# A change to a kernel

A Trainium2 kernel in Tile for eight cores. Each change is traced through the code before it is run; then its result is given, and at the end why.

## The inputs

From the reference program:

~~~python
D_MODEL = 1024
BATCH = 1
SEQ = 256
DEPTH = 2
GRID_W = 64
CTX_LEN = 256
HEAD_DIM = 64
N_HEADS_A = 8
N_KV_A = 2
N_HEADS_B = 8
N_KV_B = 2
G_A = N_HEADS_A // N_KV_A
G_B = N_HEADS_B // N_KV_B
QA = N_HEADS_A * HEAD_DIM
KVA = N_KV_A * HEAD_DIM
QB = N_HEADS_B * HEAD_DIM
KVB = N_KV_B * HEAD_DIM
IN_PROJ_WIDTH = QA + 2 * KVA + QB + 2 * KVB
IN_SPLITS = (QA, QA + KVA, QA + 2 * KVA, QA + 2 * KVA + QB, QA + 2 * KVA + QB + KVB)
MIX_OUT_WIDTH = QA + QB
WINDOW = 128
Q_BLOCK = 128
ROPE_THETA = 10000.0
ATTN_SCALE = HEAD_DIM ** -0.5
CONV_WIDTH = 3
D_FF = 2816
N_EXPERTS = 8
TOP_K = 2
D_FF_EXPERT = 3584
N_ADA = 6
EPS = 1e-6
N_ATTN_LAYERS = (DEPTH + 1) // 2
N_CONV_LAYERS = DEPTH // 2
kernel_name = 'hybrid_dit_gqa_window_shortconv_moe'
_drawn_inputs = setup_float32
def setup_float32(seed: int = 0) -> dict:
    key = jax.random.key(0)
    ks = jax.random.split(key, 25)
    f32 = jnp.float32
    D = D_MODEL
    NE, NO = N_ATTN_LAYERS, N_CONV_LAYERS
    def nrm(k, shape, scale):
        return jax.random.normal(k, shape, f32) * scale
    return {
        'x': nrm(ks[0], (BATCH, SEQ, D), 1.0),
        'c': nrm(ks[1], (BATCH, D), 1.0),
        'ctx': nrm(ks[2], (BATCH, CTX_LEN, D), 1.0),
        'c_ctx': nrm(ks[3], (D,), 1.0),
        'ada_w': nrm(ks[4], (DEPTH, D, N_ADA * D), 0.5 * D ** -0.5),
        'ada_b': nrm(ks[5], (DEPTH, N_ADA * D), 0.01),
        'norm1_g': 1.0 + nrm(ks[6], (DEPTH, D), 0.05),
        'norm2_g': 1.0 + nrm(ks[7], (DEPTH, D), 0.05),
        'attn_w_in': nrm(ks[8], (NE, D, IN_PROJ_WIDTH), D ** -0.5),
        'attn_w_out': nrm(ks[9], (NE, MIX_OUT_WIDTH, D), MIX_OUT_WIDTH ** -0.5),
        'qnorm_a': 1.0 + nrm(ks[10], (NE, HEAD_DIM), 0.05),
        'knorm_a': 1.0 + nrm(ks[11], (NE, HEAD_DIM), 0.05),
        'qnorm_b': 1.0 + nrm(ks[12], (NE, HEAD_DIM), 0.05),
        'knorm_b': 1.0 + nrm(ks[13], (NE, HEAD_DIM), 0.05),
        'sink_b': nrm(ks[14], (NE, N_HEADS_B), 0.5),
        'ffn_w_gate': nrm(ks[15], (NE, D, D_FF), D ** -0.5),
        'ffn_w_up': nrm(ks[16], (NE, D, D_FF), D ** -0.5),
        'ffn_w_down': nrm(ks[17], (NE, D_FF, D), D_FF ** -0.5),
        'conv_w_in': nrm(ks[18], (NO, D, 3 * D), D ** -0.5),
        'conv_w': nrm(ks[19], (NO, CONV_WIDTH, D), CONV_WIDTH ** -0.5),
        'conv_w_out': nrm(ks[20], (NO, D, D), D ** -0.5),
        'router_w': nrm(ks[21], (NO, D, N_EXPERTS), D ** -0.5),
        'moe_w_gate': nrm(ks[22], (NO, N_EXPERTS, D, D_FF_EXPERT), D ** -0.5),
        'moe_w_up': nrm(ks[23], (NO, N_EXPERTS, D, D_FF_EXPERT), D ** -0.5),
        'moe_w_down': nrm(ks[24], (NO, N_EXPERTS, D_FF_EXPERT, D), D_FF_EXPERT ** -0.5),
    }
def setup_float32(seed=0):
    import zlib
    import numpy as np
    out = dict(_drawn_inputs(seed))
    spreads = {}
    factors = {'qnorm_a': 8.0, 'knorm_a': 8.0, 'qnorm_b': 8.0, 'knorm_b': 8.0, 'sink_b': 8.0}
    for name, (base, spread) in spreads.items():
        noise = np.random.default_rng([zlib.crc32(name.encode()), seed]).standard_normal(out[name].shape)
        drawn = base * np.exp(spread * noise) if base else spread * noise
        out[name] = jnp.asarray(drawn.astype(out[name].dtype))
    for name, factor in factors.items():
        out[name] = (out[name] * factor).astype(out[name].dtype)
    return out
def setup_inputs():
    return {k: jnp.asarray(v).astype(jnp.bfloat16) for k, v in setup_float32(0).items()}
~~~

## The kernel

This version passes the check below.

~~~python
import numpy as np
from concourse import mybir
import concourse.bass as bass
S8 = ("core_a", "core_b", "hbm")
BF = mybir.dt.bfloat16
F32 = mybir.dt.float32
I32 = mybir.dt.int32
ACTF = mybir.ActivationFunctionType
OP = mybir.AluOpType
AX = mybir.AxisListType
G8 = [list(range(8))]
EPS = 1e-6
NEG = -1.0e30
FT = [(0, 128), (128, 128), (256, 96)]
def input_shard_spec():
    return {
        "c": (None, S8),
        "c_ctx": (S8,),
        "ada_w": (None, S8, None),
        "attn_w_out": (None, None, S8),
        "ffn_w_gate": (None, None, S8),
        "ffn_w_up": (None, None, S8),
        "ffn_w_down": (None, S8, None),
        "conv_w": (None, None, S8),
        "conv_w_out": (None, None, S8),
        "router_w": (None, S8, None),
        "moe_w_gate": (None, S8, None, None),
        "moe_w_up": (None, S8, None, None),
        "moe_w_down": (None, S8, None, None),
    }
def rope_tables():
    half = 32
    inv = (10000.0 ** (-np.arange(0, half, 2, dtype=np.float32) / half)).astype(np.float32)
    tab = np.zeros((128, 2, 68), np.float32)
    for p in range(128):
        d = p % 64
        i = d // 2
        sgn = -1.0 if d % 2 == 0 else 1.0
        if i < 16:
            a = (np.arange(4, dtype=np.float32) * inv[i]).astype(np.float32)
            tab[p, 0, 0:4] = np.cos(a)
            tab[p, 1, 0:4] = sgn * np.sin(a)
        else:
            a = (np.arange(64, dtype=np.float32) * inv[i - 16]).astype(np.float32)
            tab[p, 0, 4:68] = np.cos(a)
            tab[p, 1, 4:68] = sgn * np.sin(a)
    return np.ascontiguousarray(tab.reshape(128, 136))
def const_bf():
    import ml_dtypes
    i = np.arange(128)
    ident = np.eye(128, dtype=np.float32)
    tri = (i[:, None] < i[None, :]).astype(np.float32)
    bd = (i[:, None] // 64 == i[None, :] // 64).astype(np.float32)
    return np.concatenate([ident, tri, bd], axis=1).astype(ml_dtypes.bfloat16)
def const_masks():
    import ml_dtypes
    i = np.arange(128)
    le = np.where(i[None, :] <= i[:, None], 0.0, NEG)
    ge = np.where(i[None, :] >= i[:, None], 0.0, NEG)
    b = np.concatenate([le, ge], axis=1)
    return np.concatenate([np.zeros_like(b), b], axis=0).astype(ml_dtypes.bfloat16)
def const_flags():
    f = np.zeros((2, 128, 4), np.float32)
    f[0, :, 0] = 1.0
    f[0, :, 2] = NEG
    f[1, :, 1] = 1.0
    return f.reshape(256, 4)
def kernel(tc, ins, outs):
    nc = tc.nc
    V, S, P, T, Y = nc.vector, nc.scalar, nc.gpsimd, nc.tensor, nc.sync
    out = outs[0]
    def gather(dst, src, pattern="R p f -> S p R f", kind="repeat"):
        with tc.collective(replica_groups=G8, shared_outs=[dst], sems=1) as cc:
            (recv,) = cc.sems
            inc = cc.remote_dma_broadcast_einops(dst, src, remote_sem=recv, **{kind: pattern})
            cc.wait_inc(recv, inc, acquire=[dst])
    def after(inst, gate):
        tc.add_manual_dep(inst.ins, gate.ins.name, mybir.DependencyInfo(mybir.DependencyClass.Sync, mybir.DependencyReason.DATA), reason="phase")
    def load(out, in_, gate=None, eng=Y):
        i = eng.dma_start(out=out, in_=in_)
        if gate is not None:
            after(i, gate)
        return i
    rope_d = nc.inline_tensor(rope_tables(), name="rope_tab")
    cbf_d = nc.inline_tensor(const_bf(), name="const_bf")
    msk_d = nc.inline_tensor(const_masks(), name="const_msk")
    flg_d = nc.inline_tensor(const_flags(), name="const_flg")
    with tc.sbuf_pool(name="big", bufs=1) as bigp, tc.sbuf_pool(name="sb", bufs=1) as pool, tc.psum_pool(name="ps", bufs=7) as pp, tc.psum_pool(name="pw", bufs=1) as pw, tc.manual_schedule(engines={mybir.EngineType.PE, mybir.EngineType.Activation, mybir.EngineType.DVE, mybir.EngineType.SP}):
        def big(shape, dt, name, kb):
            return bigp.tile(shape, dt, name=name, offset=int(kb * 1024))
        def rcv(shape=(128, 8, 256), dt=BF, name="rcv"):
            small = shape[2] < 64
            return pool.tile(list(shape), dt, name=name, tag="rcs" if small else "rcv", bufs=2)
        def snd():
            return pool.tile([128, 8, 256], BF, name="snd", tag="snd", bufs=2)
        def sb(shape, dt, name, **kw):
            return pool.tile(shape, dt, name=name, **kw)
        def bank(dt=F32):
            return pp.tile([128, 512 if dt == F32 else 1024], dt, name="bank", tag="bank")
        wgv = ins["moe_w_gate"][0, 0].rearrange("(k p) f -> p k f", p=128)
        wuv = ins["moe_w_up"][0, 0].rearrange("(k p) f -> p k f", p=128)
        wdv = ins["moe_w_down"][0, 0].rearrange("(f p) d -> p f d", p=128)
        SLOTS = [0, 1, 2, 3, 4, 13, 14, 15, 16, 17, 12, 11, 8, 9, 10, 5, 6, 7, 0, 1, 2]
        chunks = {}
        halves = [0]
        def stream(n, gate=None):
            for _ in range(n):
                g, sub = divmod(halves[0], 6)
                half, kind = divmod(sub, 3) if g < 6 else ((0, 0), (0, 1), (1, 0), (1, 1), (0, 2), (1, 2))[sub]
                i = 3 * g + kind
                halves[0] += 1
                if not half:
                    chunks[i] = big([128, 4, 1024] if kind == 2 else [128, 8, 512], BF, "wch%d" % i, 8 * SLOTS[i])
                w = chunks[i]
                if kind == 2:
                    step = 1 if halves[0] == 42 else 2
                    for f in range(2 * half, 2 * half + 2, step):
                        load(w[:, f:f + step], wdv[:, 4 * g + f:4 * g + f + step, :], gate)
                else:
                    o = g * 512 + half * 256
                    load(w[:, :, half * 256:half * 256 + 256], (wgv, wuv)[kind][:, :, o:o + 256], gate)
        c2 = sb([128, 2], BF, "c2")
        ada = [big([128, 6144], BF, "ada0", 64), big([128, 6144], BF, "ada1", 76)]
        cbf = sb([128, 384], BF, "cbf")
        xx = big([128, 4, 1024], BF, "xx", 88)
        vecs = sb([128, 128], BF, "vecs")
        win = big([128, 8, 320], BF, "win", 112)
        w3 = ins["attn_w_in"][0].rearrange("(k p) n -> p k n", p=128)
        pv = V.partition_id()
        load(c2[:, 0:1], ins["c"][0, :].rearrange("(p o) -> p o", o=1))
        load(c2[:, 1:2], ins["c_ctx"][:].rearrange("(p o) -> p o", o=1), eng=S)
        S.preload_act_table_set("natural_log_exp_and_others")
        load(ada[0][:, 0:2048], ins["ada_w"][0, :, 0:2048])
        for t in range(2):
            load(xx[:, 2 + t, :], ins["x"][0, t * 128:(t + 1) * 128, :])
        pid = Y.partition_id()
        isb = pid // 4
        kvo = (pid // 2) * 64 + isb * 640
        load(vecs[0:96, :], ins["ada_b"][:, :].rearrange("l (g p) -> (l g) p", p=128))
        load(vecs[96:112, :], ins["norm1_g"][:, :].rearrange("l (g p) -> (l g) p", p=128))
        load(vecs[112:128, :], ins["norm2_g"][:, :].rearrange("l (g p) -> (l g) p", p=128))
        ec = sb([128, 2], F32, "ec")
        S.activation(ec[:], c2[:], ACTF.Exp, scale=-1.0)
        load(cbf[:], cbf_d[:, :], eng=S)
        ident, tri, bdiag = [cbf[:, i * 128:(i + 1) * 128] for i in range(3)]
        zer = sb([128, 512], BF, "zer")
        P.memset(zer[:], 0.0)
        epsc = sb([128, 1], F32, "epsc")
        P.memset(epsc[:], EPS)
        ones = sb([128, 128], BF, "ones")
        P.memset(ones[:], 1.0)
        onesf = sb([128, 128], F32, "onesf")
        P.memset(onesf[:], 1.0)
        mhalf = sb([128, 2], F32, "mhalf")
        P.memset(mhalf[:], -0.5)
        iota1 = sb([128, 256], BF, "iota1")
        P.iota(iota1[:], pattern=[[1, 256]], base=1, channel_multiplier=0, allow_small_or_imprecise_dtypes=True)
        wb = pw.tile([128, 512], F32, name="wb")
        def warm(n):
            for _ in range(n):
                T.matmul(wb[:, 128:512], zer[:, 0:128], zer[:, 0:384], start=True, stop=True)
        V.tensor_scalar(ec[:], ec[:], 1.0, None, op0=OP.add)
        V.reciprocal(ec[:], ec[:])
        sc2 = sb([128, 2], BF, "sc2")
        V.tensor_tensor(sc2[:], c2[:], ec[:], op=OP.mult)
        sc2p = sb([128, 40], BF, "sc2p")
        P.memset(sc2p[:], 0.0)
        V.tensor_copy(sc2p[:, 0:1], sc2[:, 0:1])
        e1s = sb([128, 32], F32, "e1s")
        warm(6)
        for g in range(16):
            T.matmul(wb[:, 2 * g:2 * g + 2], ada[0][:, g * 128:(g + 1) * 128], sc2[:], start=True, stop=True)
        g1 = V.tensor_copy(e1s[:], wb[:, 0:32])
        e1r = rcv((128, 8, 32), F32, name="e1r")
        gather(e1r[:], e1s[:])
        identf = sb([128, 128], F32, "identf")
        tpv = bank(BF)
        warm(5)
        T.transpose(tpv[:, 0:128], vecs[:], ident)
        warm(7)
        load(win[:, :, 0:128], w3[:, :, bass.ds(pid * 128 + isb * 256, 128)], g1)
        load(xx[:, 0:2, :], ins["ctx"][0].rearrange("(t p) d -> p t d", p=128), g1)
        load(win[:, :, 128:192], w3[:, :, bass.ds(kvo + 512, 64)], g1)
        load(win[:, :, 256:320], w3[:, :, bass.ds(kvo + 640, 64)], g1)
        ropec = sb([128, 2, 68], F32, "ropec")
        load(ropec[:], rope_d[:, :].rearrange("p (t a) -> p t a", t=2), g1)
        nv = sb([4, 2, 64], BF, "nv")
        for i, n in enumerate(("qnorm_a", "qnorm_b", "knorm_a", "knorm_b")):
            load(nv[i:i + 1], ins[n][0:1, :].unsqueeze(1).to_broadcast([1, 2, 64]), g1)
        flg = sb([128, 4], F32, "flg")
        load(flg[:], flg_d[bass.ds(isb * 128, 128), :], g1)
        load(ada[0][:, 2048:4096], ins["ada_w"][0, :, 2048:4096], g1)
        load(ada[0][:, 4096:6144], ins["ada_w"][0, :, 4096:6144], g1)
        sink = sb([128, 2], BF, "sink")
        load(sink[:], ins["sink_b"][0:1, bass.ds((pid % 4) * 2, 2)].to_broadcast([128, 2]), g1)
        msk = sb([128, 2, 128], BF, "msk")
        load(msk[:], msk_d[bass.ds(isb * 128, 128), :].rearrange("p (a f) -> p a f", a=2), g1)
        wo = sb([128, 8, 128], BF, "wo")
        load(wo[:], ins["attn_w_out"][0].rearrange("(r p) n -> p r n", p=128), g1)
        cw3 = sb([3, 128], BF, "cw3")
        load(cw3[:], ins["conv_w"][0], g1)
        rw = sb([128, 8], BF, "rw")
        load(rw[:], ins["router_w"][0], g1)
        load(ada[1][:, 0:3072], ins["ada_w"][1, :, 0:3072], g1)
        load(ada[1][:, 3072:6144], ins["ada_w"][1, :, 3072:6144], g1)
        junk = big([128, 2, 1024], BF, "junk", 132)
        ssx = sb([128, 4], F32, "ssx")
        hT = big([128, 8, 512], BF, "hT", 104)
        rs = sb([128, 4], F32, "rs")
        dgx = big([128, 4, 128], BF, "dgx", 99)
        vT = sb([128, 128], F32, "vT")
        m0 = sb([128, 16, 2], F32, "m0")
        A0 = sb([128, 8, 2], F32, "A0")
        def stats(h):
            sl = slice(2 * h, 2 * h + 2)
            V.scalar_tensor_tensor(junk[:, 1], xx[:, 2 * h, :], 1.0, xx[:, 2 * h, :], op0=OP.mult, op1=OP.mult, accum_out=ssx[:, 2 * h:2 * h + 1])
            S.activation(junk[:, 0], xx[:, 2 * h + 1, :], ACTF.Square, accum_out=ssx[:, 2 * h + 1:2 * h + 2])
            S.activation(rs[:, sl], ssx[:, sl], ACTF.Ln, scale=1.0 / 1024, bias=epsc[:])
            S.activation(rs[:, sl], rs[:, sl], ACTF.Exp, scale=-0.5)
        def diags(h):
            for t in (2 * h, 2 * h + 1):
                V.tensor_scalar(dgx[:, t], ident, rs[:, t:t + 1], None, op0=OP.mult)
        def transp(h):
            tps = [bank() for _ in range(4)]
            for k in range(8):
                for t in range(2):
                    o = (k % 2) * 256 + t * 128
                    T.matmul(tps[k // 2][:, o:o + 128], xx[:, 2 * h + t, k * 128:(k + 1) * 128], dgx[:, 2 * h + t], start=True, stop=True)
            return tps
        def modulate(h, tps):
            j = 1 - h
            for k in range(8):
                src = tps[k // 2][:, (k % 2) * 256:(k % 2) * 256 + 256]
                dst = hT[:, k, 256 * h:256 * h + 256]
                if (k // 2) % 2:
                    S.activation(dst, src, ACTF.Identity, scale=A0[:, k, j:j + 1], bias=m0[:, k, j:j + 1])
                else:
                    V.tensor_scalar(dst, src, A0[:, k, j:j + 1], m0[:, k, j:j + 1], op0=OP.mult, op1=OP.add)
        stats(1)
        S.copy(identf[:], ident)
        V.tensor_copy(vT[:], tpv[:, 0:128])
        V.tensor_reduce(m0[:], e1r[:].rearrange("p r c -> p c r"), axis=AX.X, op=OP.add)
        V.tensor_tensor(m0[:], m0[:], vT[:, 0:16].unsqueeze(2).to_broadcast([128, 16, 2]), op=OP.add)
        diags(1)
        V.scalar_tensor_tensor(A0[:], m0[:, 8:16, :], 1.0, vT[:, 96:104].unsqueeze(2).to_broadcast([128, 8, 2]), op0=OP.add, op1=OP.mult)
        tps1 = transp(1)
        modulate(1, tps1)
        stats(0)
        nvs = sb([4, 128], BF, "nvs")
        nv2 = nv[:].rearrange("p h (i two) -> p (h i) two", two=2)
        nvs2 = nvs[:].rearrange("p (i two) -> p i two", two=2)
        for e in range(2):
            P.tensor_copy(nvs2[:, :, e], nv2[:, :, 1 - e])
        wsw = big([128, 8, 256], BF, "wsw", 140)
        w5 = win[:, :, 0:256].rearrange("p k (i two) -> p k i two", two=2)
        ws5 = wsw[:].rearrange("p k (i two) -> p k i two", two=2)
        for e in range(2):
            P.tensor_copy(ws5[:, :, 0:64, e], w5[:, :, 0:64, 1 - e])
        P.tensor_copy(win[:, :, 192:256], win[:, :, 128:192])
        for e in range(2):
            P.tensor_copy(ws5[:, :, 64:128, e], w5[:, :, 64:128, 1 - e])
        pa, pk, pc = bank(), bank(), bank()
        psq, psqw, pskw = pa[:, 0:256], pa[:, 256:512], pc[:, 0:256]
        psv = pc[:, 256:512]
        for k in range(8):
            T.matmul(psq, win[:, k, 0:128], hT[:, k, 256:512], start=(k == 0), stop=(k == 7))
        for k in range(8):
            T.matmul(psqw, wsw[:, k, 0:128], hT[:, k, 256:512], start=(k == 0), stop=(k == 7))
        sq = big([128, 3, 256], BF, "sq", 125)
        rn = big([128, 3, 256], F32, "rn", 126.5)
        tt = big([128, 4, 256], F32, "tt", 121)
        S.activation(sq[:, 0], psq, ACTF.Square)
        diags(0)
        cosT = big([128, 256], F32, "cosT", 117)
        sinT = big([128, 256], F32, "sinT", 118)
        for j, dst in enumerate((cosT, sinT)):
            P.tensor_tensor(dst[:].rearrange("p (r c) -> p r c", r=4), ropec[:, j, 0:4].unsqueeze(2).to_broadcast([128, 4, 64]),
                            ropec[:, j, 4:68].unsqueeze(1).to_broadcast([128, 4, 64]), op=OP.add)
        for k in range(8):
            T.matmul(pk[:, 256:512], win[:, k, 128:256], hT[:, k, 256:512], start=(k == 0), stop=(k == 7))
        tps0 = transp(0)
        for k in range(8):
            T.matmul(pskw, wsw[:, k, 128:256], hT[:, k, 256:512], start=(k == 0), stop=(k == 7))
        tpg = wb[:].bitcast(BF)
        T.transpose(tpg[:, 128:132], nv[:].rearrange("p h d -> p (h d)"), ident[0:4, 0:4])
        T.transpose(tpg[:, 132:136], nvs[:], ident[0:4, 0:4])
        for t in (2, 3):
            for k in range(8):
                T.matmul(psv[:, t * 64:t * 64 + 64], hT[:, k, t * 128:(t + 1) * 128], win[:, k, 256:320], start=(k == 0), stop=(k == 7))
        S.activation(sq[:, 1], pk[:, 256:512], ACTF.Square)
        modulate(0, tps0)
        gc = sb([128, 8], F32, "gc")
        V.tensor_copy(gc[:], tpg[:, 128:136])
        gsel = sb([128, 4], F32, "gsel")
        gc2 = gc[:].rearrange("p (x ab) -> p x ab", ab=2)
        V.tensor_scalar(gsel[:], gc2[:, :, 0], flg[:, 0:1], None, op0=OP.mult)
        V.scalar_tensor_tensor(gsel[:], gc2[:, :, 1], flg[:, 1:2], gsel[:], op0=OP.mult, op1=OP.add)
        pst = bank()
        T.matmul(pst[:, 0:256], bdiag, sq[:, 0], start=True, stop=True)
        T.matmul(pst[:, 256:512], bdiag, sq[:, 1], start=True, stop=True)
        V.scalar_tensor_tensor(tt[:, 0], psq, gsel[:, 0:1], cosT[:], op0=OP.mult, op1=OP.mult)
        V.scalar_tensor_tensor(tt[:, 1], psqw, gsel[:, 2:3], sinT[:], op0=OP.mult, op1=OP.mult)
        V.scalar_tensor_tensor(tt[:, 2], pk[:, 256:512], gsel[:, 1:2], cosT[:], op0=OP.mult, op1=OP.mult)
        V.scalar_tensor_tensor(tt[:, 3], pskw, gsel[:, 3:4], sinT[:], op0=OP.mult, op1=OP.mult)
        P.tensor_tensor(tt[:, 0], tt[:, 0], tt[:, 1], op=OP.add)
        V.tensor_tensor(tt[:, 2], tt[:, 2], tt[:, 3], op=OP.add)
        S.activation(rn[:, 0:2].rearrange("p a q -> p (a q)"), pst[:], ACTF.Ln, scale=1.0 / 64, bias=epsc[:])
        S.activation(rn[:, 0:2], rn[:, 0:2], ACTF.Exp, scale=-0.5)
        s8 = sb([128, 2], F32, "s8")
        V.tensor_scalar(s8[:], sink[:], flg[:, 1:2], flg[:, 2:3], op0=OP.mult, op1=OP.add)
        V.tensor_scalar(s8[:], s8[:], -1.0, None, op0=OP.mult)
        pkc = bank()
        for k in range(8):
            T.matmul(pkc[:, 0:256], win[:, k, 128:256], hT[:, k, 0:256], start=(k == 0), stop=(k == 7))
        S.activation(sq[:, 2], pkc[:, 0:256], ACTF.Square)
        for t in (0, 1):
            for k in range(8):
                T.matmul(psv[:, t * 64:t * 64 + 64], hT[:, k, t * 128:(t + 1) * 128], win[:, k, 256:320], start=(k == 0), stop=(k == 7))
        T.matmul(pst[:, 0:256], bdiag, sq[:, 2], start=True, stop=True)
        S.activation(rn[:, 2], pst[:, 0:256], ACTF.Ln, scale=1.0 / 64, bias=epsc[:])
        S.activation(rn[:, 2], rn[:, 2], ACTF.Exp, scale=-0.5)
        qT = big([128, 256], F32, "qT", 129.5)
        kT = big([128, 512], F32, "kT", 97)
        V.tensor_tensor(qT[:], tt[:, 0], rn[:, 0], op=OP.mult)
        V.tensor_tensor(kT[:, 256:512], tt[:, 2], rn[:, 1], op=OP.mult)
        V.scalar_tensor_tensor(kT[:, 0:256], pkc[:, 0:256], gsel[:, 1:2], rn[:, 2], op0=OP.mult, op1=OP.mult)
        vv = big([128, 4, 64], BF, "vv", 130.5)
        S.copy(vv[:].rearrange("p t d -> p (t d)"), psv)
        e1bs = sb([128, 32], F32, "e1bs")
        for g in range(16, 48):
            T.matmul(wb[:, g - 16:g + 24], ada[0][:, g * 128:(g + 1) * 128], sc2p[:], start=True, stop=True)
        gb = V.tensor_copy(e1bs[:], wb[:, 0:32])
        e1br = rcv((128, 8, 32), F32, name="e1br")
        gather(e1br[:], e1bs[:])
        wgu = big([128, 8, 704], BF, "wgu", 40)
        load(wgu[:, :, 0:352], ins["ffn_w_gate"][0].rearrange("(k p) n -> p k n", p=128), gb)
        load(wgu[:, :, 352:704], ins["ffn_w_up"][0].rearrange("(k p) n -> p k n", p=128), gb)
        mx = sb([128, 4], F32, "mx")
        pr = big([128, 4, 512], BF, "pr", 136)
        skb = big([128, 4, 64], F32, "skb", 131)
        rd = big([128, 256], F32, "rd", 132)
        pT = big([128, 4, 4, 128], BF, "pT", 100)
        sps = []
        for qt in range(2):
            two = [bank(), bank()]
            sps.extend(two)
            kt = 3 - qt
            for h in range(2):
                hp = slice(64 * h, 64 * h + 64)
                T.matmul(two[h][:], qT[hp, qt * 128:(qt + 1) * 128], kT[hp, :], start=True, stop=False)
            for h in range(2):
                T.matmul(two[h][:, kt * 128:(kt + 1) * 128], ident, msk[:, qt], start=False, stop=True)
        tpp = [bank(BF) for _ in range(3)]
        skd = sb([128, 4], F32, "skd")
        def u_max(u):
            c = slice(u, u + 1)
            g = V.reduce_max(mx[:, c], sps[u][:], axis=AX.X)
            V.scalar_tensor_tensor(mx[:, c], mx[:, c], -0.125, s8[:, u % 2:u % 2 + 1], op0=OP.mult, op1=OP.min)
            return g
        def u_exp(u):
            S.activation(pr[:, u], sps[u][:], ACTF.Exp, scale=0.125, bias=mx[:, u:u + 1])
        def q_sink(qt):
            sl = slice(2 * qt, 2 * qt + 2)
            S.activation(skd[:, sl], skd[:, sl], ACTF.Exp)
            P.tensor_copy(skb[:, sl], skd[:, sl].unsqueeze(2).to_broadcast([128, 2, 64]))
        def q_sub(qt):
            sl = slice(2 * qt, 2 * qt + 2)
            V.tensor_tensor(skd[:, sl], mx[:, sl], s8[:], op=OP.subtract)
        def u_tr(u):
            for kt in range(4):
                o = (u == 1) * 512 + kt * 128
                T.transpose(tpp[max(u - 1, 0)][:, o:o + 128], pr[:, u, kt * 128:(kt + 1) * 128], ident)
        def u_ev(u, copy, lo=0, hi=512):
            o = (u == 1) * 512
            copy(pT[:, u].rearrange("p k q -> p (k q)")[:, lo:hi], tpp[max(u - 1, 0)][:, o + lo:o + hi])
        def q_den0(qt):
            for h in range(2):
                T.matmul(pd[qt][64 * h:64 * h + 64, 0:128], skb[:, 2 * qt + h], identf[:], start=True, stop=False)
        def q_den(qt):
            for kt in range(4):
                for h in range(2):
                    T.matmul(pd[qt][64 * h:64 * h + 64, 0:128], ones[:, 0:64], pT[:, 2 * qt + h, kt, :], start=False, stop=(kt == 3))
        def q_pv(qt):
            for kt in range(4):
                for h in range(2):
                    T.matmul(po[64 * h:64 * h + 64, qt * 128:qt * 128 + 128], vv[:, kt, :], pT[:, 2 * qt + h, kt, :], start=(kt == 0), stop=(kt == 3))
        def q_rec(qt):
            qs = slice(qt * 128, qt * 128 + 128)
            S.activation(rd[:, qs], pd[qt][:, 0:128], ACTF.Ln)
            S.activation(rd[:, qs], rd[:, qs], ACTF.Exp, scale=-1.0)
        e1cs = sb([128, 48], F32, "e1cs")
        def e1c(lo, hi):
            for g in range(lo, hi):
                T.matmul(wb[:, g:g + 40], ada[1][:, g * 128:(g + 1) * 128], sc2p[:], start=True, stop=True)
        e1c(0, 24)
        stream(2, u_max(0))
        u_exp(0)
        u_max(1)
        u_tr(0)
        u_exp(1)
        e1c(24, 48)
        q_sub(0)
        u_max(2)
        u_tr(1)
        q_sink(0)
        u_exp(2)
        u_max(3)
        u_tr(2)
        u_exp(3)
        u_ev(0, V.tensor_copy)
        q_sub(1)
        u_ev(1, V.tensor_copy)
        po, pd = bank(), [bank(), bank()]
        q_den0(0)
        u_tr(3)
        q_sink(1)
        u_ev(2, V.tensor_copy)
        q_den(0)
        q_pv(0)
        u_ev(3, V.tensor_copy)
        q_rec(0)
        q_den0(1)
        q_den(1)
        q_pv(1)
        q_rec(1)
        S.preload_act_table_set("silu_and_others")
        e2s = pool.tile([128, 256], BF, name="e2s", tag="h1")
        mods = sb([128, 80], F32, "mods")
        m3 = mods[:].rearrange("p (j k) -> p j k", k=8)
        own = sb([128, 10], F32, "own")
        V.tensor_reduce(mods[:, 0:32], e1br[:].rearrange("p r c -> p c r"), axis=AX.X, op=OP.add)
        V.tensor_copy(e1cs[:], wb[:, 0:48])
        V.tensor_tensor(mods[:, 0:32], mods[:, 0:32], vT[:, 16:48], op=OP.add)
        xown = pool.tile([128, 2, 128], BF, name="xown", tag="h2")
        V.tensor_copy(xown[:], xx[:, 2:4, bass.ds(pv * 128, 128)])
        Bf = sb([128, 8, 32], BF, "Bf")
        P.memset(Bf[:], 0.0)
        V.tensor_copy(Bf[:, :, 0], m3[:, 1, :])
        for qt in range(2):
            qs = slice(qt * 128, qt * 128 + 128)
            ge2 = V.tensor_tensor(e2s[:, qs], po[:, qs], rd[:, qs], op=OP.mult)
        e2r = rcv(name="e2r")
        e1cr = rcv((128, 8, 48), F32, name="e1cr")
        with tc.collective(replica_groups=G8, shared_outs=[e2r[:], e1cr[:]], sems=2) as cc:
            inc = [cc.remote_dma_broadcast_einops(d, x, remote_sem=cc.sems[i], repeat="R p f -> S p R f") for i, (d, x) in enumerate(((e2r[:], e2s[:]), (e1cr[:], e1cs[:])))]
            cc.wait_inc(cc.sems[0], inc[0], acquire=[e2r[:]])
            cc.wait_inc(cc.sems[1], inc[1], acquire=[e1cr[:]])
        stream(1, ge2)
        V.tensor_copy(own[:, 0:4].unsqueeze(2), m3[:, 0:4, bass.ds(pv, 1)])
        vown = sb([128, 4], F32, "vown")
        V.tensor_copy(vown[:].unsqueeze(2), vT[:, 96:128].rearrange("p (j k) -> p j k", k=8)[:, :, bass.ds(pv, 1)])
        Afo = sb([128, 1], F32, "Afo")
        V.scalar_tensor_tensor(Afo[:], own[:, 2:3], 1.0, vown[:, 2:3], op0=OP.add, op1=OP.mult)
        xoT = sb([128, 256], BF, "xoT")
        warm(2)
        tp = bank(BF)
        for t in range(2):
            T.transpose(tp[:, t * 128:(t + 1) * 128], xown[:, t, :], ident)
        V.tensor_copy(xoT[:], tp[:, 0:256])
        T.transpose(tpg[:, 136:139], cw3[:], ident[0:3, 0:3])
        cw = sb([128, 3], F32, "cw")
        V.tensor_copy(cw[:], tpg[:, 136:139])
        dgw = sb([128, 3, 128], BF, "dgw")
        for j in range(3):
            V.tensor_scalar(dgw[:, j], ident, cw[:, j:j + 1], None, op0=OP.mult)
        bf6 = sb([128, 6], F32, "bf6")
        pbf = bank()
        for j in range(2):
            for i, (o, n) in enumerate(FT):
                for k in range(8):
                    T.matmul(pbf[0:n, 96 * j + 32 * i:96 * j + 32 * i + 32], wgu[:, k, 352 * j + o:352 * j + o + n], Bf[:, k, :], start=(k == 0), stop=(k == 7))
        for i, (o, n) in enumerate(FT):
            V.tensor_copy(bf6[0:n, i:6:3], pbf[0:n, 32 * i:192:96])
        warm(5)
        def residual(pm, gain, base, scale, name):
            xT = sb([128, 256], F32, "x" + name)
            V.scalar_tensor_tensor(xT[:], pm[:, 0:256], gain, base[:], op0=OP.mult, op1=OP.add)
            es = sb([128, 256], BF, "es" + name)
            ss = sb([128, 2], F32, "ss" + name)
            sqx = pool.tile([128, 256], BF, name="sqx", tag="sqx", bufs=2)
            g = V.tensor_scalar(es[:], xT[:], scale, None, op0=OP.mult)
            S.activation(sqx[:], xT[:], ACTF.Square)
            pl = bank()
            warm(4)
            for t in range(2):
                T.matmul(pl[:, t:t + 1], sqx[:, t * 128:(t + 1) * 128], ones[:, 0:1], start=True, stop=True)
            V.tensor_copy(ss[:], pl[:, 0:2])
            er = rcv(name="er" + name)
            sr = rcv((128, 8, 2), F32, name="sr" + name)
            with tc.collective(replica_groups=G8, shared_outs=[er[:], sr[:]], sems=2) as cc:
                inc = [cc.remote_dma_broadcast_einops(d[:], x[:], remote_sem=cc.sems[i], repeat="R p f -> S p R f") for i, (d, x) in enumerate(((er, es), (sr, ss)))]
                cc.wait_inc(cc.sems[0], inc[0], acquire=[er[:]])
                cc.wait_inc(cc.sems[1], inc[1], acquire=[sr[:]])
            warm(11)
            return xT, er, sr, g
        rgate = [None]
        def rstd_bcast(er):
            ms = pool.tile([128, 2], F32, name="ms", tag="ms", bufs=2)
            rgate[0] = V.tensor_reduce(ms[:], er[:].rearrange("p r c -> p c r"), axis=AX.X, op=OP.add)
            V.tensor_scalar(ms[:], ms[:], 1.0 / 1024, EPS, op0=OP.mult, op1=OP.add)
            P.tensor_tensor(ms[:], ms[:], mhalf[:], op=OP.pow)
            dg = pool.tile([128, 2, 128], F32, name="dg", tag="dg")
            V.tensor_tensor(dg[:], identf[:].unsqueeze(1).to_broadcast([128, 2, 128]), ms[:].unsqueeze(2).to_broadcast([128, 2, 128]), op=OP.mult)
            pb = bank()
            T.matmul(pb[:, 0:256], onesf[:], dg[:].rearrange("p t q -> p (t q)"), start=True, stop=True)
            r = pool.tile([128, 256], F32, name="rb", tag="rb")
            S.copy(r[:], pb[:, 0:256])
            return r
        pm = bank()
        for r in range(8):
            T.matmul(pm[:, 0:256], wo[:, r, :], e2r[:, r, :], start=(r == 0), stop=(r == 7))
        x1T, e3r, s3r, ge3 = residual(pm, own[:, 0:1], xoT, Afo[:], "1")
        wdn = big([128, 3, 1024], BF, "wdn", 51)
        load(wdn[:, 0:2, :], ins["ffn_w_down"][0, 0:256, :].rearrange("(k p) n -> p k n", p=128), ge3)
        load(wdn[0:96, 2, :], ins["ffn_w_down"][0, 256:352, :], ge3)
        wci = big([128, 8, 384], BF, "wci", 57)
        w4 = ins["conv_w_in"][0].rearrange("(k p) n -> p k n", p=128)
        for i in range(3):
            load(wci[:, :, i * 128:(i + 1) * 128], w4[:, :, bass.ds(pid * 128 + i * 1024, 128)], ge3)
        wco = sb([128, 8, 128], BF, "wco")
        load(wco[:], ins["conv_w_out"][0].rearrange("(k p) n -> p k n", p=128), ge3)
        V.tensor_reduce(mods[:, 32:80], e1cr[:].rearrange("p r c -> p c r"), axis=AX.X, op=OP.add)
        V.tensor_tensor(mods[:, 32:80], mods[:, 32:80], vT[:, 48:96], op=OP.add)
        V.tensor_copy(own[:, 4:10].unsqueeze(2), m3[:, 4:10, bass.ds(pv, 1)])
        Aco = sb([128, 2], F32, "Aco")
        V.scalar_tensor_tensor(Aco[:, 0:1], own[:, 5:6], 1.0, vown[:, 1:2], op0=OP.add, op1=OP.mult)
        V.scalar_tensor_tensor(Aco[:, 1:2], own[:, 8:9], 1.0, vown[:, 3:4], op0=OP.add, op1=OP.mult)
        Bc = sb([128, 8, 32], BF, "Bc")
        P.memset(Bc[:], 0.0)
        V.tensor_copy(Bc[:, :, 0], m3[:, 4, :])
        Am = sb([128, 8], F32, "Am")
        V.scalar_tensor_tensor(Am[:], m3[:, 8, :], 1.0, vT[:, 120:128], op0=OP.add, op1=OP.mult)
        rwf = sb([128, 8], F32, "rwf")
        V.tensor_copy(rwf[:], rw[:])
        rwA = sb([128, 8], F32, "rwA")
        V.tensor_scalar(rwA[:], rw[:], Aco[:, 1:2], None, op0=OP.mult)
        Bmo = sb([128, 128], F32, "Bmo")
        V.tensor_scalar(Bmo[:], onesf[:], own[:, 7:8], None, op0=OP.mult)
        e7s = sb([128, 154], F32, "e7s")
        h3 = lambda er, k: er[:, k, :]
        actT = sb([128, 3, 256], BF, "actT")
        fps = []
        for i, (o, n) in enumerate(FT):
            ps = bank()
            fps.append(ps)
            for j in range(2):
                for k in range(8):
                    T.matmul(ps[0:n, 256 * j:256 * j + 256], wgu[:, k, 352 * j + o:352 * j + o + n], h3(e3r, k), start=(k == 0), stop=(k == 7))
            if i == 0:
                r1 = rstd_bcast(s3r)
                stream(3, rgate[0])
        for i, (o, n) in enumerate(FT):
            gu = pool.tile([128, 2, 256], F32, name="gu", tag="gu", bufs=2)
            V.tensor_tensor(gu[0:n], fps[i][0:n, :].rearrange("p (j q) -> p j q", j=2), r1[0:n].unsqueeze(1).to_broadcast([n, 2, 256]), op=OP.mult)
            sg = pool.tile([128, 256], F32, name="sg", tag="sg", bufs=2)
            S.activation(sg[0:n], gu[0:n, 0], ACTF.Silu, bias=bf6[0:n, i:i + 1])
            V.scalar_tensor_tensor(actT[0:n, i], gu[0:n, 1], bf6[0:n, 3 + i:4 + i], sg[0:n], op0=OP.add, op1=OP.mult)
        e4s = snd()
        dps = [bank() for _ in range(4)]
        for i, (o, n) in ((0, FT[0]), (1, FT[1]), (2, FT[2])):
            for j in range(8):
                T.matmul(dps[j // 2][:, 256 * (j % 2):256 * (j % 2) + 256], wdn[0:n, i, j * 128:(j + 1) * 128], actT[0:n, i], start=(i == 0 and j % 2 == 0), stop=(i == 2 and j % 2 == 1))
        for jp in range(4):
            ge4 = (V.tensor_copy if jp % 2 else S.copy)(e4s[:, 2 * jp:2 * jp + 2].rearrange("p j q -> p (j q)"), dps[jp][:])
        e4r = rcv(name="e4r")
        gather(e4r[:], e4s[:], "R p S f -> S p R f", "rearrange")
        stream(1, ge4)
        warm(3)
        bc3 = sb([128, 3], F32, "bc3")
        pb = bank()
        for j in range(3):
            for k in range(8):
                T.matmul(pb[:, 32 * j:32 * j + 32], wci[:, k, 128 * j:128 * j + 128], Bc[:, k, :], start=(k == 0), stop=(k == 7))
        V.tensor_copy(bc3[:], pb[:, 0:96:32])
        T.matmul(wb[:, 48:56], Bmo[:], rwf[:], start=True, stop=True)
        V.tensor_copy(e7s[:, 146:154], wb[:, 48:56])
        warm(6)
        pm = bank()
        for r in range(8):
            mm = T.matmul(pm[:, 0:256], ident, e4r[:, r, :], start=(r == 0), stop=(r == 7))
            if r == 0:
                stream(1, mm)
        x2T, e5r, s5r, ge5 = residual(pm, own[:, 3:4], x1T, Aco[:, 0:1], "2")
        stream(1, ge5)
        cps = [bank(), bank(), bank()]
        for j in (1, 2, 0):
            for k in range(8):
                T.matmul(cps[j][:, 0:256], wci[:, k, 128 * j:128 * j + 128], h3(e5r, k), start=(k == 0), stop=(k == 7))
                if j == 2 and k == 4:
                    r2 = rstd_bcast(s5r)
                    stream(3, rgate[0])
        gu1 = pool.tile([128, 2, 256], F32, name="gu1", tag="gu", bufs=2)
        gu2 = pool.tile([128, 2, 256], F32, name="gu2", tag="gu", bufs=2)
        tcg, tu, tb = gu1[:, 0], gu1[:, 1], gu2[:, 0]
        z = pool.tile([128, 256], BF, name="z", tag="h2")
        V.tensor_tensor(tcg, cps[1][:, 0:256], r2[:], op=OP.mult)
        S.activation(tcg, tcg, ACTF.Identity, bias=bc3[:, 1:2])
        V.tensor_tensor(tu, cps[2][:, 0:256], r2[:], op=OP.mult)
        V.scalar_tensor_tensor(z[:], tu, bc3[:, 2:3], tcg, op0=OP.add, op1=OP.mult)
        V.tensor_tensor(tb, cps[0][:, 0:256], r2[:], op=OP.mult)
        warm(3)
        pz = bank()
        T.matmul(pz[:, 0:256], dgw[:, 1], z[:], start=True, stop=False)
        T.matmul(pz[:, 1:256], dgw[:, 0], z[:, 0:255], start=False, stop=False)
        T.matmul(pz[:, 0:255], dgw[:, 2], z[:, 1:256], start=False, stop=True)
        e6s = pool.tile([128, 256], BF, name="e6s", tag="h1")
        ge6 = V.scalar_tensor_tensor(e6s[:], tb, bc3[:, 0:1], pz[:, 0:256], op0=OP.add, op1=OP.mult)
        e6r = rcv(name="e6r")
        gather(e6r[:], e6s[:])
        stream(1, ge6)
        warm(11)
        pm = bank()
        for r in range(8):
            mm = T.matmul(pm[:, 0:256], wco[:, r, :], e6r[:, r, :], start=(r == 0), stop=(r == 7))
            if r == 0:
                stream(1, mm)
        x3T = pool.tile([128, 256], F32, name="x3T", tag="x1")
        V.scalar_tensor_tensor(x3T[:], pm[:, 0:256], own[:, 6:7], x2T[:], op0=OP.mult, op1=OP.add)
        x3b = sb([128, 256], BF, "x3b")
        V.tensor_copy(x3b[:], x3T[:])
        x3q = pool.tile([128, 256], BF, name="x3q", tag="sqx", bufs=2)
        S.activation(x3q[:], x3T[:], ACTF.Square)
        warm(3)
        tp = bank(BF)
        for t in range(2):
            T.transpose(tp[:, t * 128:(t + 1) * 128], x3b[:, t * 128:(t + 1) * 128], ident)
        S.copy(e7s[:, 0:128].bitcast(BF), tp[:, 0:256])
        pl = bank()
        for t in range(2):
            T.matmul(pl[:, 8 * t:8 * t + 8], x3T[:, t * 128:(t + 1) * 128], rwA[:], start=True, stop=True)
            T.matmul(pl[:, 16 + t:17 + t], x3q[:, t * 128:(t + 1) * 128], ones[:, 0:1], start=True, stop=True)
        V.tensor_copy(e7s[:, 128:144], pl[:, 0:16])
        ge7 = V.tensor_scalar(e7s[:, 144:146], pl[:, 16:18], 1.0 / 1024, EPS / 8, op0=OP.mult, op1=OP.add)
        e7r = rcv((128, 8, 154), F32, name="e7r")
        gather(e7r[:], e7s[:])
        stream(36 - halves[0], ge7)
        warm(11)
        dgg = pool.tile([128, 2, 128], F32, name="dgg", tag="dg")
        V.tensor_scalar(dgg[:, 0], identf[:], own[:, 9:10], None, op0=OP.mult)
        pg = bank()
        T.matmul(pg[:, 0:128], onesf[:], dgg[:, 0], start=True, stop=True)
        warm(5)
        g2r = sb([128, 128], F32, "g2r")
        V.tensor_copy(g2r[:], pg[:, 0:128])
        L = sb([128, 26], F32, "L")
        r3 = sb([128, 2], F32, "r3")
        V.tensor_reduce(r3[:], e7r[:, :, 144:146].rearrange("p r c -> p c r"), axis=AX.X, op=OP.add)
        P.tensor_tensor(r3[:], r3[:], mhalf[:, 0:2], op=OP.pow)
        V.tensor_reduce(L[:], e7r[:, :, 128:154].rearrange("p r c -> p c r"), axis=AX.X, op=OP.add)
        lg = sb([128, 2, 8], F32, "lg")
        top = sb([128, 2, 8], F32, "top")
        for t in range(2):
            V.scalar_tensor_tensor(lg[:, t], L[:, 8 * t:8 * t + 8], r3[:, t:t + 1], L[:, 18:26], op0=OP.mult, op1=OP.add)
        le = sb([128, 2], F32, "le")
        V.tensor_copy(le[:].unsqueeze(2), lg[:, :, bass.ds(pv, 1)])
        for t in range(2):
            V.max(top[:, t], lg[:, t])
        sel = sb([128, 2], BF, "sel")
        V.tensor_tensor(sel[:], le[:], top[:, :, 1], op=OP.is_ge)
        gt = sb([128, 2], F32, "gt")
        V.tensor_tensor(gt[:], top[:, :, 0], top[:, :, 1], op=OP.add)
        V.scalar_tensor_tensor(gt[:], gt[:], -0.5, le[:], op0=OP.mult, op1=OP.add)
        S.activation(gt[:], gt[:], ACTF.Tanh)
        pyx = [bank() for _ in range(3)]
        gath = [bank() for _ in range(4)]
        for b in gath[0:3]:
            T.matmul(b[:], zer[0:1, 0:128], zer[0:1, :], start=True, stop=True)
        for b in pyx[1:]:
            T.matmul(b[:], zer[0:1, 0:128], zer[0:1, :], start=True, stop=False)
        pos = gath[3][:, 0:3]
        T.matmul(pos[:, 0:1], tri, sel[:, 0:1], start=True, stop=True)
        T.matmul(pos[:, 1:2], tri, sel[:, 1:2], start=True, stop=False)
        T.matmul(pos[:, 1:2], ones[:], sel[:, 0:1], start=False, stop=True)
        T.matmul(pos[:, 2:3], ones[:], sel[:, 0:1], start=True, stop=False)
        T.matmul(pos[:, 2:3], ones[:], sel[:, 1:2], start=False, stop=True)
        warm(4)
        ps1 = sb([128, 2], F32, "ps1")
        cnt = sb([128, 3], I32, "cnt")
        cntf = sb([128, 2], F32, "cntf")
        V.scalar_tensor_tensor(ps1[:], pos[:, 0:2], 1.0, sel[:], op0=OP.add, op1=OP.mult)
        V.tensor_scalar(cnt[:, 0:1], pos[:, 2:3], 1.0, None, op0=OP.max)
        NS = 256
        Pr = sb([128, 2, NS], BF, "Pr")
        Pg = sb([128, 2, NS], BF, "Pg")
        for t in range(2):
            V.tensor_scalar(Pr[:, t], iota1[:, 0:NS], ps1[:, t:t + 1], r3[:, t:t + 1], op0=OP.is_equal, op1=OP.mult)
        def count_reg(eng, col, idx, top):
            v = nc.values_load(cnt[0:1, col:col + 1], engines=(eng.engine,), min_val=1, max_val=top, skip_runtime_bounds_check_because="made by max or add from a count of 256 tokens")
            reg = eng.shape_register(idx)
            eng.move_shape([reg], [[(1, v)]])
            return reg
        sreg, areg, vreg0 = count_reg(T, 0, 0, 256), count_reg(S, 0, 0, 256), count_reg(V, 0, 0, 256)
        hg = pool.tile([128, 8, 256], BF, name="hg", tag="hg")
        for kp in range(4):
            ps = gath[kp]
            for kk in range(2):
                k = 2 * kp + kk
                for t in range(2):
                    T.matmul(ps[:, kk * 256:kk * 256 + NS].shape_from_register(sreg), e7r[:, k, t * 64:(t + 1) * 64].bitcast(BF), Pr[:, t].shape_from_register(sreg), start=(t == 0), stop=(t == 1))
            for kk in range(2):
                k = 2 * kp + kk
                if kp % 2:
                    V.tensor_scalar(hg[:, k].shape_from_register(vreg0), ps[:, kk * 256:kk * 256 + NS].shape_from_register(vreg0), Am[:, k:k + 1], m3[:, 7, k:k + 1], op0=OP.mult, op1=OP.add)
                else:
                    S.activation(hg[:, k].shape_from_register(areg), ps[:, kk * 256:kk * 256 + NS].shape_from_register(areg), ACTF.Identity, scale=Am[:, k:k + 1], bias=m3[:, 7, k:k + 1])
        warm(2)
        V.tensor_scalar(cntf[:, 0:1], cnt[:, 0:1], 128.5, 511.0, op0=OP.is_ge, op1=OP.mult)
        V.tensor_scalar(cnt[:, 1:2], cntf[:, 0:1], 1.0, None, op0=OP.add)
        V.tensor_scalar(cntf[:, 1:2], cnt[:, 0:1], -12.0, 900.0, op0=OP.mult, op1=OP.add)
        V.tensor_scalar(cnt[:, 2:3], cntf[:, 1:2], 1.0, 384.0, op0=OP.max, op1=OP.min)
        V.tensor_scalar(gt[:], gt[:], 0.5, 0.5, op0=OP.mult, op1=OP.add)
        for t in range(2):
            V.tensor_scalar(Pg[:, t], iota1[:, 0:NS], ps1[:, t:t + 1], gt[:, t:t + 1], op0=OP.is_equal, op1=OP.mult)
        gub = gath[0:3]
        py = [gath[3]] + pyx
        wreg = None
        ysb = pool.tile([128, 2, 1024], BF, name="ysb", tag="snd", bufs=2)
        P.memset(ysb[:, 1, :], 0.0)
        ats = {}
        def gate_up(n):
            g, f = divmod(n, 4)
            wg, wu = chunks[3 * g], chunks[3 * g + 1]
            ps = gub[n % 3]
            for j, w in enumerate((wg, wu)):
                for k in range(8):
                    T.matmul(ps[:, 256 * j:256 * j + 256].shape_from_register(sreg), w[:, k, f * 128:(f + 1) * 128], hg[:, k, 0:256].shape_from_register(sreg), start=(k == 0), stop=(k == 7))
            sg = pool.tile([128, NS], F32, name="sgm", tag="sg", bufs=2)
            S.activation(sg[:], ps[:, 0:NS], ACTF.Silu)
            at = pool.tile([128, NS], BF, name="atm", tag="atm", bufs=4)
            V.tensor_tensor(at[:], ps[:, 256:256 + NS], sg[:], op=OP.mult)
            ats[n] = at
        def down(n, hhs=(0, 1)):
            g, f = divmod(n, 4)
            wd, at = chunks[3 * g + 2], ats[n]
            for hh in hhs:
                T.matmul(py[hh][:], at[:, 0:128], wd[:, f, hh * 512:(hh + 1) * 512], start=(n == 0), stop=(n == 27))
                T.matmul(py[2 + hh][:].shape_from_register(wreg), at[:, 128:256], wd[:, f, hh * 512:(hh + 1) * 512].shape_from_register(wreg), start=False, stop=(n == 27))
        for n in range(28):
            if n >= 20:
                for _ in range(2):
                    T.matmul(wb[:, 128:512].shape_from_register(freg), zer[:, 0:128], zer[:, 0:384].shape_from_register(freg), start=True, stop=True)
            gate_up(n)
            if n == 1:
                wreg = count_reg(T, 1, 1, 512)
                freg = count_reg(T, 2, 2, 384)
                PgT = pool.tile([128, 2, 256], BF, name="PgT", tag="rb")
                tp = wb[:].bitcast(BF)
                for s in range(2):
                    for t in range(2):
                        T.transpose(tp[:, s * 256 + t * 128:s * 256 + t * 128 + 128], Pg[:, t, s * 128:(s + 1) * 128], ident)
                V.tensor_copy(PgT[:].rearrange("p s q -> p (s q)"), tp[:, 0:512])
            if n == 2:
                vreg = count_reg(V, 1, 0, 512)
            if 2 <= n < 26:
                down(n - 2)
            if n == 5:
                stream(6)
        for n in (24, 25, 26):
            down(n)
        e8a = pool.tile([128, 2, 8, 128], BF, name="e8a", tag="snd", bufs=2)
        e9a = pool.tile([128, 2, 8, 128], BF, name="e9a", tag="hg")
        e8r = pool.tile([128, 2, 8, 128], BF, name="e8r", tag="rcv", bufs=2)
        x4 = pool.tile([128, 2, 128], F32, name="x4", tag="dg")
        e9s = sb([128, 2, 128], BF, "e9s")
        for hh in range(2):
            down(27, (hh,))
        for hh in range(2):
            cs = slice(hh * 512, hh * 512 + 512)
            (V.tensor_copy if hh else S.copy)(ysb[:, 0, cs], py[hh][:])
            V.tensor_copy(ysb[:, 1, cs].shape_from_register(vreg), py[2 + hh][:].shape_from_register(vreg))
        for hh in range(2):
            cs = slice(hh * 512, hh * 512 + 512)
            for t in range(2):
                ps = bank()
                T.matmul(ps[:], PgT[:, 0, t * 128:(t + 1) * 128], ysb[:, 0, cs], start=True, stop=False)
                T.matmul(ps[:].shape_from_register(wreg), PgT[:, 1, t * 128:(t + 1) * 128], ysb[:, 1, cs].shape_from_register(wreg), start=False, stop=True)
                (V.tensor_copy if t else S.copy)(e8a[:, t, 4 * hh:4 * hh + 4, :], ps[:].rearrange("p (j d) -> p j d", j=4))
        with tc.collective(replica_groups=G8, shared_outs=[e8r[:, 0], e8r[:, 1]], sems=2) as cc:
            inc = [cc.remote_dma_broadcast_einops(e8r[:, t], e8a[:, t], remote_sem=cc.sems[t], rearrange="R p S f -> S p R f") for t in range(2)]
            for t in range(2):
                cc.wait_inc(cc.sems[t], inc[t], acquire=[e8r[:, t]])
        warm(11)
        for t in range(2):
            pm = bank()
            for r in range(8):
                T.matmul(pm[:, 0:128], ident, e8r[:, t, r, :], start=(r == 0), stop=(r == 7))
            V.tensor_tensor(x4[:, t], pm[:, 0:128], g2r[:], op=OP.mult)
            V.tensor_tensor(e9s[:, t], x4[:, t], e7s[:, t * 64:t * 64 + 64].bitcast(BF), op=OP.add)
        with tc.collective(replica_groups=G8, shared_outs=[e9a[:, 0], e9a[:, 1]], sems=2) as cc:
            inc = [cc.remote_dma_broadcast_einops(e9a[:, t], e9s[:, t], remote_sem=cc.sems[t], repeat="R p d -> S p R d") for t in range(2)]
            for t in range(2):
                cc.wait_inc(cc.sems[t], inc[t], acquire=[e9a[:, t]])
        for t in range(2):
            Y.dma_start(out=out[0, t * 128:(t + 1) * 128, :], in_=e9a[:, t].rearrange("p r d -> p (r d)"))
~~~

## The check

Each version is built for the chip and then run in the instruction-level simulator with its race detector on. The run must end, and the outputs must be finite and agree with the reference within bounds. A version can fail by a data race, a semaphore race, a deadlock, NaN or inf, wrong values, a read of memory that it has not written, or a refusal by the build. The simulator fills memory that was never written with NaN and refuses most reads of bytes that still belong to an earlier tile. Tile gives a tile its slot at its first write; tiles of one tag take their slots in the order in which the code first writes them, while other ready work may be reordered; a deadlock over slots is found when the kernel is built.

## Change 1, to the kernel above

~~~diff
--- before.py
+++ after.py
@@ -51,20 +51,20 @@
     ident = np.eye(128, dtype=np.float32)
     tri = (i[:, None] < i[None, :]).astype(np.float32)
     bd = (i[:, None] // 64 == i[None, :] // 64).astype(np.float32)
-    return np.concatenate([ident, tri, bd], axis=1).astype(ml_dtypes.bfloat16)
+    c = np.concatenate([ident, tri, bd], axis=1).astype(ml_dtypes.bfloat16)
+    return np.concatenate([np.ascontiguousarray(c).view(np.float32), rope_tables()], axis=1)
 def const_masks():
     import ml_dtypes
     i = np.arange(128)
     le = np.where(i[None, :] <= i[:, None], 0.0, NEG)
     ge = np.where(i[None, :] >= i[:, None], 0.0, NEG)
     b = np.concatenate([le, ge], axis=1)
-    return np.concatenate([np.zeros_like(b), b], axis=0).astype(ml_dtypes.bfloat16)
-def const_flags():
+    m = np.concatenate([np.zeros_like(b), b], axis=0).astype(ml_dtypes.bfloat16)
     f = np.zeros((2, 128, 4), np.float32)
     f[0, :, 0] = 1.0
     f[0, :, 2] = NEG
     f[1, :, 1] = 1.0
-    return f.reshape(256, 4)
+    return np.concatenate([np.ascontiguousarray(m).view(np.float32), f.reshape(256, 4)], axis=1)
 def kernel(tc, ins, outs):
     nc = tc.nc
     V, S, P, T, Y = nc.vector, nc.scalar, nc.gpsimd, nc.tensor, nc.sync
@@ -81,10 +81,8 @@
         if gate is not None:
             after(i, gate)
         return i
-    rope_d = nc.inline_tensor(rope_tables(), name="rope_tab")
     cbf_d = nc.inline_tensor(const_bf(), name="const_bf")
     msk_d = nc.inline_tensor(const_masks(), name="const_msk")
-    flg_d = nc.inline_tensor(const_flags(), name="const_flg")
     with tc.sbuf_pool(name="big", bufs=1) as bigp, tc.sbuf_pool(name="sb", bufs=1) as pool, tc.psum_pool(name="ps", bufs=7) as pp, tc.psum_pool(name="pw", bufs=1) as pw, tc.manual_schedule(engines={mybir.EngineType.PE, mybir.EngineType.Activation, mybir.EngineType.DVE, mybir.EngineType.SP}):
         def big(shape, dt, name, kb):
             return bigp.tile(shape, dt, name=name, offset=int(kb * 1024))
@@ -121,7 +119,7 @@
                     load(w[:, :, half * 256:half * 256 + 256], (wgv, wuv)[kind][:, :, o:o + 256], gate)
         c2 = sb([128, 2], BF, "c2")
         ada = [big([128, 6144], BF, "ada0", 64), big([128, 6144], BF, "ada1", 76)]
-        cbf = sb([128, 384], BF, "cbf")
+        cbf = sb([128, 328], F32, "cbf")
         xx = big([128, 4, 1024], BF, "xx", 88)
         vecs = sb([128, 128], BF, "vecs")
         win = big([128, 8, 320], BF, "win", 112)
@@ -142,7 +140,8 @@
         ec = sb([128, 2], F32, "ec")
         S.activation(ec[:], c2[:], ACTF.Exp, scale=-1.0)
         load(cbf[:], cbf_d[:, :], eng=S)
-        ident, tri, bdiag = [cbf[:, i * 128:(i + 1) * 128] for i in range(3)]
+        ident, tri, bdiag = [cbf[:, i * 64:(i + 1) * 64].bitcast(BF) for i in range(3)]
+        ropec = cbf[:, 192:328].rearrange("p (t a) -> p t a", t=2)
         zer = sb([128, 512], BF, "zer")
         P.memset(zer[:], 0.0)
         epsc = sb([128, 1], F32, "epsc")
@@ -182,19 +181,17 @@
         load(xx[:, 0:2, :], ins["ctx"][0].rearrange("(t p) d -> p t d", p=128), g1)
         load(win[:, :, 128:192], w3[:, :, bass.ds(kvo + 512, 64)], g1)
         load(win[:, :, 256:320], w3[:, :, bass.ds(kvo + 640, 64)], g1)
-        ropec = sb([128, 2, 68], F32, "ropec")
-        load(ropec[:], rope_d[:, :].rearrange("p (t a) -> p t a", t=2), g1)
+        load(ada[0][:, 2048:4096], ins["ada_w"][0, :, 2048:4096], g1)
         nv = sb([4, 2, 64], BF, "nv")
         for i, n in enumerate(("qnorm_a", "qnorm_b", "knorm_a", "knorm_b")):
             load(nv[i:i + 1], ins[n][0:1, :].unsqueeze(1).to_broadcast([1, 2, 64]), g1)
-        flg = sb([128, 4], F32, "flg")
-        load(flg[:], flg_d[bass.ds(isb * 128, 128), :], g1)
-        load(ada[0][:, 2048:4096], ins["ada_w"][0, :, 2048:4096], g1)
         load(ada[0][:, 4096:6144], ins["ada_w"][0, :, 4096:6144], g1)
+        mskf = sb([128, 132], F32, "mskf")
+        load(mskf[:], msk_d[bass.ds(isb * 128, 128), :], g1)
+        msk = mskf[:, 0:128].bitcast(BF).rearrange("p (a f) -> p a f", a=2)
+        flg = mskf[:, 128:132]
         sink = sb([128, 2], BF, "sink")
         load(sink[:], ins["sink_b"][0:1, bass.ds((pid % 4) * 2, 2)].to_broadcast([128, 2]), g1)
-        msk = sb([128, 2, 128], BF, "msk")
-        load(msk[:], msk_d[bass.ds(isb * 128, 128), :].rearrange("p (a f) -> p a f", a=2), g1)
         wo = sb([128, 8, 128], BF, "wo")
         load(wo[:], ins["attn_w_out"][0].rearrange("(r p) n -> p r n", p=128), g1)
         cw3 = sb([3, 128], BF, "cw3")
~~~

### Trace

1. The hunks in order.
 - `const_bf` now returns the three bf16 blocks viewed as float32, with `rope_tables()` appended along axis 1.
 - `const_masks` returns the mask pairs viewed as float32, with the flag table appended; `const_flags` goes.
 - `rope_d` and `flg_d` go.
 - `cbf` becomes a `[128, 328]` F32 tile.
 - `ident, tri, bdiag` become bitcast slices of it, and `ropec` becomes a view of its last 136 columns.
 - On the SP queue, the `ropec`, `flg` and `msk` loads go. The `ada[0][:, 2048:4096]` load moves ahead of the `nv` loads. One `mskf` load `[128, 132]` stands before `sink`, and `msk` and `flg` are views of it.
 - No PSUM bank, semaphore or pool tag with shared buffers is touched.

2. Widths of the first constant. `ident`, `tri` and `bd` are 128 columns each, so 384 bf16, which is 768 bytes a row. Viewed as float32 that is 192 words. `rope_tables()` returns `tab.reshape(128, 136)` in float32. The sum is 192 + 136 = 328, equal to the tile's width. The array passed to `view` is made contiguous, and its last axis of 384 bf16 divides evenly. `rope_tables` stands above `const_bf` in the file and is called only at build time, so the name resolves.

3. Does any stage convert the packed bits instead of copying them? `np.concatenate` of two float32 arrays keeps float32 and copies bits. Words such as 0x00003F80 are subnormal as float32. The DRAM tensor is float32 and so is `cbf`, hence `load(cbf[:], cbf_d[:, :], eng=S)` has equal dtypes on both sides. The Trainium skill's DMA page ties a cast during a DMA to the gpsimd path only; no cast is asked for here, so the ACT queue is a legal issuer. The bits arrive unchanged.

4. The slices. `ident` is `cbf[:, 0:64].bitcast(BF)`: bytes 0 to 255 of each row, 128 bf16. `tri` is words 64 to 127, bytes 256 to 511. `bdiag` is words 128 to 191, bytes 512 to 767. `ropec` is words 192 to 327, bytes 768 to 1311, giving `[128, 2, 68]` with t outermost. The old load used the same `"p (t a) -> p t a"` order, so `ropec[:, 0]` is still cosine and `ropec[:, 1]` still sine. Every start is a multiple of 4 bytes, so both dtypes are aligned.

5. Uses of those names, since they are access patterns now. `ident` was already an access pattern before the change, and is used as `ident`, `ident[0:4, 0:4]` and `ident[0:3, 0:3]`. `ropec` is used only as `ropec[:, j, 0:4]` and `ropec[:, j, 4:68]` with `unsqueeze` and `to_broadcast`, indexing that an access pattern takes. The matmul and transpose operands keep bf16: `T.transpose(tpv[:, 0:128], vecs[:], ident)` has bf16 on input, identity and output. `bdiag` against `sq`, and `tri` against `sel`, stay bf16 pairs. No operand becomes fp32 by accident.

6. Who writes the rope bytes before the first read? Previously a load gated on `g1`; now the ACT-queue load of `cbf`, issued after the first `Exp` and with no gate. Readers are `P.tensor_tensor(dst..., ropec[:, j, 0:4]...)` on gpsimd, later in the code. They read the same tile that the DMA writes, so Tile records read after write and emits the wait. No later instruction writes `cbf`, so no overwrite hazard arises with any of its readers. Closed by the single write.

7. Second constant. `le` and `ge` are 128 by 128, `b` is `[128, 256]`, and `m` is `[256, 256]` bf16, viewed as `[256, 128]` words. `f.reshape(256, 4)` adds 4, giving 132, equal to `mskf`. Does a packed pair form a NaN pattern? bf16 of -1e30 has an exponent well below all ones, and the high half sets the exponent of the word, so a pair reads as a finite float32 or, with a zero high half, a subnormal. In `const_bf` the halves are 0 and 0x3F80, finite as well.

8. Row selection. `msk_d[bass.ds(isb * 128, 128), :]` picks rows 0 to 127 for cores 0 to 3 and 128 to 255 for cores 4 to 7. Both old loads used that same offset. Core 0 gets zero masks with flags (1, 0, NEG, 0); core 5 gets the window masks with flags (0, 1, 0, 0). The flag block and the mask block share row ranges, so the pairing holds.

9. The views. `msk` is 128 words bitcast to 256 bf16, then `(a f)` with a = 2, so `msk[:, 0]` is `le` and `msk[:, 1]` is `ge`, as the single remaining use `msk[:, qt]` expects. `flg` is words 128 to 131, a float32 `[128, 4]`. It is read as `flg[:, 0:1]`, `flg[:, 1:2]` and `flg[:, 2:3]`, `[128, 1]` scalars in one dtype. No `flg[:]` or `msk[:]` remains.

10. Could the flags now arrive after their readers on DVE? The first reader is `V.tensor_scalar(gsel[:], gc2[:, :, 0], flg[:, 0:1], ...)`. The `mskf` load precedes it in code and is the tile's only write, so DVE waits on its completion. A cycle would need the SP queue to hold this load behind something DVE makes after `gsel`. Every load ahead of it is ungated or gated on `g1`, which is `V.tensor_copy(e1s[:], wb[:, 0:32])`, earlier on DVE. No cycle exists.

11. The moved `ada[0][:, 2048:4096]` load. It writes columns that only the loop `for g in range(16, 48)` reads, beginning at 2048. The first loop, g 0 to 15, reads columns 0 to 2047. Its gate `g1` is unchanged, and the `4096:6144` load still follows. No `win`, `xx` or `nv` bytes lie in the 64 to 76 KiB range it fills. Only the order of independent transfers changes.

12. Space. `cbf` is 1312 bytes where 768 and 544 stood; `mskf` is 528 where 512 and 16 stood. Payload is unchanged and there are two fewer tiles, so there is no growth.

13. Weighing. Widths, byte offsets, row choice, dtypes and dependencies all agree with the former separate tables. The riskiest new access is the gpsimd read of `ropec` from a tile loaded on the ACT queue; it is closed by `load(cbf[:], cbf_d[:, :], eng=S)`, which writes all 328 words of that tile once. The forecast is that the version passes.

Verdict before the run: it passes the check (chance of passing: 96 in 100).

### Result

The version passed the check.

## Why change 1 passed

A near version produced NaN or inf:

~~~text
concourse.bass_interp.WorkerFailure: Worker process crashed during simulation: 1 (exit code 1), 2 (exit code 1), 3 (exit code 1), 4 (exit code 1), 5 (exit code 1), 6 (exit code 1), 8 (exit code 1)
Worker 1 raised bass_rust.NonfiniteError: const_bf has 280 nan elements, 0.3334603658536585%
(The other workers' errors are in this exception's `raised`, and on stderr.)
~~~

From that version to this one:

~~~diff
--- before.py
+++ after.py
@@ -53,5 +53,5 @@
     bd = (i[:, None] // 64 == i[None, :] // 64).astype(np.float32)
     c = np.concatenate([ident, tri, bd], axis=1).astype(ml_dtypes.bfloat16)
-    return np.concatenate([c, rope_tables().view(ml_dtypes.bfloat16)], axis=1)
+    return np.concatenate([np.ascontiguousarray(c).view(np.float32), rope_tables()], axis=1)
 def const_masks():
     import ml_dtypes
@@ -65,5 +65,5 @@
     f[0, :, 2] = NEG
     f[1, :, 1] = 1.0
-    return np.concatenate([m, f.reshape(256, 4).view(ml_dtypes.bfloat16)], axis=1)
+    return np.concatenate([np.ascontiguousarray(m).view(np.float32), f.reshape(256, 4)], axis=1)
 def kernel(tc, ins, outs):
     nc = tc.nc
@@ -120,5 +120,5 @@
         c2 = sb([128, 2], BF, "c2")
         ada = [big([128, 6144], BF, "ada0", 64), big([128, 6144], BF, "ada1", 76)]
-        cbf = sb([128, 656], BF, "cbf")
+        cbf = sb([128, 328], F32, "cbf")
         xx = big([128, 4, 1024], BF, "xx", 88)
         vecs = sb([128, 128], BF, "vecs")
@@ -141,6 +141,6 @@
         S.activation(ec[:], c2[:], ACTF.Exp, scale=-1.0)
         load(cbf[:], cbf_d[:, :], eng=S)
-        ident, tri, bdiag = [cbf[:, i * 128:(i + 1) * 128] for i in range(3)]
-        ropec = cbf[:, 384:656].bitcast(F32).rearrange("p (t a) -> p t a", t=2)
+        ident, tri, bdiag = [cbf[:, i * 64:(i + 1) * 64].bitcast(BF) for i in range(3)]
+        ropec = cbf[:, 192:328].rearrange("p (t a) -> p t a", t=2)
         zer = sb([128, 512], BF, "zer")
         P.memset(zer[:], 0.0)
@@ -187,8 +187,8 @@
             load(nv[i:i + 1], ins[n][0:1, :].unsqueeze(1).to_broadcast([1, 2, 64]), g1)
         load(ada[0][:, 4096:6144], ins["ada_w"][0, :, 4096:6144], g1)
-        mskf = sb([128, 264], BF, "mskf")
+        mskf = sb([128, 132], F32, "mskf")
         load(mskf[:], msk_d[bass.ds(isb * 128, 128), :], g1)
-        msk = mskf[:, 0:256].rearrange("p (a f) -> p a f", a=2)
-        flg = mskf[:, 256:264].bitcast(F32)
+        msk = mskf[:, 0:128].bitcast(BF).rearrange("p (a f) -> p a f", a=2)
+        flg = mskf[:, 128:132]
         sink = sb([128, 2], BF, "sink")
         load(sink[:], ins["sink_b"][0:1, bass.ds((pid % 4) * 2, 2)].to_broadcast([128, 2]), g1)
~~~

The likeliest break was the dtype under which two kinds of bits share one table. The return of `const_bf` now views the bf16 blocks as float32 and appends `rope_tables()` unchanged. Each float32 word made from two bf16 entries holds only 0 and 0x3F80 halves, so it is finite or subnormal, and the cosines and sines remain real float32. `cbf = sb([128, 328], F32, "cbf")` matches, and `.bitcast(BF)` on words 0 to 191 gives back `ident`, `tri` and `bdiag`.

The near version did the reverse: `rope_tables().view(ml_dtypes.bfloat16)`. The lower half of a float32 is arbitrary mantissa bits. Where its bits 14 to 7 are all ones and a lower bit is set, it reads as a bf16 NaN. The message counts 280 NaN elements at 0.33346%, and 280 / (128 × 656) is that figure, so the whole bf16 table was tested under its declared dtype. The kernel would have bitcast those bytes back before use, but the load reads `cbf_d[:, :]` without a bitcast, as bf16, and that read is refused.

The rule: data is judged finite in the dtype of the view through which an instruction or a DMA reads it, which is the declared dtype only where the read takes no bitcast. The skill pages supplied state no such check. The near version on a chip: not run.

The trace in hindsight. The forecast was right. Steps 3 and 7 decide it: bits are copied, not converted, and the packed bf16 pairs in `const_bf` form no float32 NaN. No step's conclusion is false; step 11 gives the span of the whole `ada0` tile, 64 to 76 KiB, as the range the moved load fills, while columns 2048 to 4095 are 68 to 72 KiB of it. Recounted: 192 + 136 = 328 words; 768 + 544 = 1312 bytes. The pass settles step 7's question about NaN patterns in the simulator, and the dependency doubts of steps 6 and 10. Step 13 names the gpsimd read of `ropec` as the riskiest access; the near version shows that the dtype of the packed table was the riskier point, which step 7 had closed. No step rested on left-out lines.

To carry over. When constants of two dtypes are packed into one table, check every element for NaN under the dtype of each view through which it is read, the load's included, since halves of a float32 read as bf16 can be NaN while pairs of 0 and 1.0 in bf16 read as float32 cannot.
